# A change to a kernel

A Trainium2 kernel in Tile for eight cores. Each change is traced through the code before it is run; then its result is given, and at the end why.

## The inputs

From the reference program:

~~~python
D_MODEL = 2048
BATCH = 1
SEQ = 256
DEPTH = 1
GDN_HEADS = 8
GDN_DK = 128
GDN_DV = 128
GDN_CONV = 4
GDN_CHUNK = 64
FOX_HEADS = 8
FOX_DH = 128
FOX_BLOCK = 128
MEM_LEN = 256
MEM_HEADS = 4
MEM_DH = 256
D_FF = 4 * D_MODEL
N_BRANCH = 3
EPS = 1e-6
GDN_QK = GDN_HEADS * GDN_DK
GDN_V = GDN_HEADS * GDN_DV
GDN_QKV = 2 * GDN_QK + GDN_V
FOX_W = FOX_HEADS * FOX_DH
MEM_W = MEM_HEADS * MEM_DH
IN_SPLITS = (GDN_QKV, GDN_V, GDN_HEADS, GDN_HEADS, FOX_W, FOX_W, FOX_W, FOX_HEADS, MEM_W, N_BRANCH * D_MODEL)
D_IN = 2 * GDN_QK + 2 * GDN_V + 2 * GDN_HEADS + 3 * FOX_W + FOX_HEADS + MEM_W + N_BRANCH * D_MODEL
kernel_name = "hybrid_gdn_fox_memory_block"
_drawn_inputs = setup_float32
def setup_float32(seed: int = 0) -> dict:
    key = jax.random.key(0)
    ks = jax.random.split(key, 24)
    L, D = DEPTH, D_MODEL
    nrm = lambda k, shape, fan_in: jax.random.normal(k, shape, jnp.float32) * (fan_in ** -0.5)
    gain = lambda k, shape: 1.0 + 0.02 * jax.random.normal(k, shape, jnp.float32)
    a_log = jnp.log(jax.random.uniform(ks[5], (L, GDN_HEADS), jnp.float32, 1.0, 16.0))
    dt = jnp.exp(jax.random.uniform(ks[6], (L, GDN_HEADS), jnp.float32, np.log(1e-3), np.log(1e-1)))
    dt_bias = dt + jnp.log(-jnp.expm1(-dt))
    return {
        "x": jax.random.normal(ks[0], (BATCH, SEQ, D), jnp.float32),
        "mem": jax.random.normal(ks[1], (BATCH, MEM_LEN, D), jnp.float32),
        "g_mix": gain(ks[2], (L, D)),
        "w_in": nrm(ks[3], (L, D, D_IN), D),
        "conv_w": nrm(ks[4], (L, GDN_CONV, GDN_QKV), GDN_CONV),
        "a_log": a_log,
        "dt_bias": dt_bias,
        "gdn_norm_g": gain(ks[7], (L, GDN_DV)),
        "fox_b_f": jax.random.uniform(ks[8], (L, FOX_HEADS), jnp.float32, 1.0, 4.0),
        "fox_q_norm": gain(ks[9], (L, FOX_DH)),
        "fox_k_norm": gain(ks[10], (L, FOX_DH)),
        "g_mem": gain(ks[11], (L, D)),
        "w_mem_kv": nrm(ks[12], (L, D, 2 * MEM_W), D),
        "mem_q_norm": gain(ks[13], (L, MEM_DH)),
        "mem_k_norm": gain(ks[14], (L, MEM_DH)),
        "w_up_gdn": nrm(ks[15], (L, GDN_V, D), GDN_V),
        "w_up_fox": nrm(ks[16], (L, FOX_W, D), FOX_W),
        "w_up_mem": nrm(ks[17], (L, MEM_W, D), MEM_W),
        "w_out": nrm(ks[18], (L, D, D), D),
        "g_mlp": gain(ks[19], (L, D)),
        "w_ff1": nrm(ks[20], (L, D, D_FF), D),
        "w_ff2": nrm(ks[21], (L, D_FF, D), D_FF),
    }
def setup_float32(seed=0):
    import zlib
    import numpy as np
    out = dict(_drawn_inputs(seed))
    spreads = {}
    factors = {'g_mix': 4.197,
     'gdn_norm_g': 8.0,
     'fox_q_norm': 8.0,
     'fox_k_norm': 8.0,
     'g_mem': 8.0,
     'mem_q_norm': 8.0,
     'mem_k_norm': 8.0,
     'g_mlp': 3.354}
    for name, (base, spread) in spreads.items():
        noise = np.random.default_rng([zlib.crc32(name.encode()), seed]).standard_normal(out[name].shape)
        drawn = base * np.exp(spread * noise) if base else spread * noise
        out[name] = __import__('jax').numpy.asarray(drawn.astype(out[name].dtype))
    for name, factor in factors.items():
        out[name] = (out[name] * factor).astype(out[name].dtype)
    return out
def setup_inputs():
    return {k: jnp.asarray(v).astype(jnp.bfloat16) for k, v in setup_float32(0).items()}
~~~

## The kernel

This version passes the check below. Parts that the changes do not touch are left out, as marked.

~~~python
import numpy as np
import ml_dtypes
import concourse.bass as bass
from concourse import mybir
from concourse.replica_groups import get_hbm_peer
AF = mybir.ActivationFunctionType
ALU = mybir.AluOpType
AX = mybir.AxisListType
BF = mybir.dt.bfloat16
F32 = mybir.dt.float32
ALL = ("core_a", "core_b", "hbm")
EPS = 1e-6
def input_shard_spec():
    cols3 = (None, None, ALL)
    return {
        "g_mlp": (None, ALL),
        "a_log": (None, ALL), "dt_bias": (None, ALL), "fox_b_f": (None, ALL),
        "w_up_gdn": cols3, "w_up_fox": cols3, "w_up_mem": cols3,
        "w_out": cols3, "w_ff1": cols3,
        "w_ff2": (None, ALL, None),
    }
def _tables():
# ... lines 23 to 32 left out
    for l in range(7):
        w = 1 << l
        J, I = i[:, None], i[None, :]
        b[:, 3 + l] = (I // (2 * w) == J // (2 * w)) & ((I // w) % 2 == 1) & ((J // w) % 2 == 0)
    return f, b.astype(ml_dtypes.bfloat16)
def kernel(tc, ins, outs):
    nc = tc.nc
    V, S, G, T, D = nc.vector, nc.scalar, nc.gpsimd, nc.tensor, nc.sync
# ... lines 41 to 47 left out
    with tc.sbuf_pool(name="sb", bufs=1) as sb, tc.psum_pool(name="pb", bufs=3) as pb, \
            tc.psum_pool(name="pg", bufs=3) as pg, tc.psum_pool(name="po", bufs=2) as po:
        def st(shape, dt, name, **kw):
            return sb.tile(shape, dt, name=name, **kw)
        def big(name, shape=None, dt=F32):
            return pb.tile(shape or [128, 512], dt, name=name, tag="big")
        def chain(name, shape=None, dt=F32):
            return pg.tile(shape or [128, 512], dt, name=name, tag="chain")
        def small(name, shape=None, dt=F32):
            return po.tile(shape or [128, 512], dt, name=name, tag="small")
        loads = []
        def after(i, *prev):
            for p in prev:
                tc.add_manual_dep(i.ins, p.ins.name, dep_order, reason="order")
            return i
        win_n = [3]
        def row(*insts):
            for a, b in zip(insts, insts[1:]):
                after(b, a)
        def ld(out_, in_, hold=None):
            i = D.dma_start(out=out_, in_=in_).ins
            if hold is not None:
                tc.add_manual_dep(i, hold.ins.name, dep_sync, reason="hold")
            if loads:
                tc.add_manual_dep(i, loads[-1].name, dep_order, reason="load order")
            if len(loads) >= 5:
                tc.add_manual_dep(i, loads[-win_n[0]].name, dep_sync, reason="load window")
            loads.append(i)
        class Order:
            def __init__(self, eng):
                self.eng, self.last = eng, []
            def __getattr__(self, op):
                f = getattr(self.eng, op)
                def run(*a, **k):
                    i = after(f(*a, **k), *self.last)
                    self.last = [i]
                    return i
                return run
# ... lines 86 to 91 left out
        oth = 128 - own
        def rows_of(src, r0, n, c0, w):
            return src[bass.ds(r0, n), bass.ds(c0, w)].rearrange("(a p) f -> p a f", p=128)
        win, wkv = ins["w_in"][0], ins["w_mem_kv"][0]
        btab = st([128, 10, 128], BF, "btab")
# ... lines 97 to 106 left out
        S.dma_start(out=btab[:, 0:1, :], in_=btab_d[:, 0:1, :])
# ... lines 108 to 112 left out
        G.dma_start(out=rows[0][:], in_=gm3[bass.ds(gmine, 1024)].rearrange("(a f) -> a f", f=128))
        G.dma_start(out=rows[2][:], in_=ins["g_mem"][0][bass.ds(gmine, 1024)].rearrange("(a f) -> a f", f=128))
        G.dma_start(out=rowc[:],
                    in_=ins["conv_w"][0].rearrange("k (s f) -> k s f", s=3)[:, :, bass.ds(pidg * 128, 128)])
        hot = st([128, 8], F32, "hot")
        G.dma_start(out=hot[:], in_=eye_d[bass.ds(pidg, 1), :].to_broadcast([128, 8]))
        G.dma_start(out=rowb[0:1, :], in_=ins["gdn_norm_g"][:, :])
        G.dma_start(out=rowb[1:2, :], in_=ins["fox_q_norm"][:, :])
        G.dma_start(out=rowb[2:3, :], in_=ins["fox_k_norm"][:, :])
        G.dma_start(out=rowb[3:5, :], in_=ins["mem_q_norm"][0].rearrange("(a f) -> a f", f=128))
        G.dma_start(out=rowb[5:7, :], in_=ins["mem_k_norm"][0].rearrange("(a f) -> a f", f=128))
        G.dma_start(out=rowb[7:9, :], in_=ins["g_mlp"][0].rearrange("(a f) -> a f", f=128))
        G.dma_start(out=rows[1][:], in_=gm3[bass.ds(gtheirs, 1024)].rearrange("(a f) -> a f", f=128))
        for tt in range(2):
            ld(xt[0][:, tt, :], ins["x"][0, tt * 128:tt * 128 + 128, bass.ds(mine, 1024)])
        ld(Wqkv[:, :, 0, :], rows_of(win, mine, 1024, hp + 1024, 256))
        for o, c0, n in ((0, 4096, 16), (16, 7184, 8)):
            D.dma_start(out=w24[:, :, o:o + n],
                        in_=win[bass.ds(mine, 1024), c0:c0 + n].rearrange("(a p) f -> p a f", p=128))
        ld(Wqkv[:, :, 1, :], rows_of(win, mine, 1024, hp, 256))
        ld(Wqkv[:, :, 2, :], rows_of(win, mine, 1024, hp + 2048, 256))
        ld(ftab[:], ftab_d[:, :, :])
        ld(btab[:, 1:, :], btab_d[:, 1:, :])
        win_n[0] = 2
        Wm = st([128, 8, 3, 256], BF, "Wm", tag="wm")
        ld(Wm[:, :, 0, :], rows_of(win, mine, 1024, hp + 7192, 256))
        mt = st([128, 2, 1024], BF, "mt", tag="mt")
        ld(mt[:], ins["mem"][0][:, bass.ds(mine, 1024)].rearrange("(t p) f -> p t f", p=128))
        ld(Wm[:, :, 1, :], rows_of(wkv, mine, 1024, hp, 256))
        ld(Wm[:, :, 2, :], rows_of(wkv, mine, 1024, hp + 1024, 256))
        Wz = st([128, 8, 4, 256], BF, "Wz", tag="wz")
        for j, c0 in ((2, 3072), (3, 6160), (0, 4112), (1, 5136)):
            ld(Wz[:, :, j, :], rows_of(win, mine, 1024, hp + c0, 256))
        for tt in range(2):
            ld(xt[1][:, tt, :], ins["x"][0, tt * 128:tt * 128 + 128, bass.ds(theirs, 1024)])
        xs = st([128, 2, 256], BF, "xs")
        D.dma_start(out=xs[:], in_=ins["x"][0][:, bass.ds(pid * 256, 256)].rearrange("(t p) f -> p t f", p=128))
        Wg = [None] * 3
        win_n[0] = 2
        for b in (2, 0, 1):
            Wg[b] = st([128, 16, 256], BF, f"Wg{b}", tag=f"f{b}")
            for i, r0 in enumerate((mine, theirs)):
                ld(Wg[b][:, 8 * i:8 * i + 8, :], rows_of(win, r0, 1024, pid * 256 + (8216 + 2048 * b), 256))
        def load_ff1(j, tag):
            t = st([128, 8, 1024], BF, f"W1{j}", tag=tag)
            for i in range(4):
                r0 = 1024 * j + 256 * i
                ld(t[:, 2 * i:2 * i + 2, :], ins["w_ff1"][0, r0:r0 + 256, :].rearrange("(a p) f -> p a f", p=128))
            return t
        OT = [None] + [st([128, 8, 256], BF, f"OT{b}", tag=f"ot{b}") for b in (1, 2)]
        OA = [st([128, 8, 128], BF, f"OA{h}", tag=f"oa{h}") for h in range(2)]
        scR = st([128, 50], F32, "scR")
        kR = st([128, 256], BF, "kR")
        qvR = st([128, 2, 256], BF, "qvR")
        mR = st([128, 1024], F32, "mR", tag="mR")
        mvR = st([128, 258], F32, "mvR")
        YT = st([128, 2, 8, 256], BF, "YT")
        X2 = st([128, 2, 8, 256], BF, "X2")
        zvR = st([128, 2, 256], BF, "zvR")
        fR = st([128, 2, 256], F32, "fR", tag="fR")
        def collective(bufs, n):
            return tc.collective(replica_groups=[list(range(8))], shared_outs=[t[:] for t in bufs], sems=n)
        def gather(cc, sems, dst, src, a2a=False):
            sem = sems.pop(0)
            pat = dict(rearrange="R p S f -> S p R f") if a2a else dict(repeat="R p f -> S p R f")
            inc = cc.remote_dma_broadcast_einops(dst, src, remote_sem=sem, **pat)
            cc.wait_inc(sem, inc, acquire=[dst])
        sent = []
        def swap(cc, sems, pairs, ns=2500):
            use = [sems.pop(0) for _ in pairs]
            for arm in tc.SwitchCoreId([mybir.EngineType.Pool], n=128):
                p = get_hbm_peer(arm.pa)
                for sem, (dst, src) in zip(use, pairs):
                    sent[:] = [cc.remote_dma(dst, src, remote_sem=sem, pid=p.peer_pid, routing_id=p.peer_routing_id,
                                             dma_engine_mask=p.peer_dma_mask)]
            for sem, (dst, _) in zip(use, pairs):
                cc.wait_inc(sem, bin(p.peer_dma_mask).count("1"), acquire=[dst], expected_ns=ns)
        with collective([OT[1], OT[2], *OA, scR, kR, qvR, mR, mvR, zvR, fR, YT, X2], 16) as cc:
            sems = list(cc.sems)
            ones = st([128, 128], BF, "ones")
            V.memset(ones[:], 1.0)
            onesf = st([128, 128], F32, "onesf")
            V.memset(onesf[:], 1.0)
            cst = st([128, 8], F32, "cst")
            V.memset(cst[:, 0:4], -0.5)
            V.memset(cst[:, 4:8], 0.5)
            def powr(dst, src, scale, eps, e=-0.5):
                n = src.shape[-1]
                G.tensor_scalar(dst, src, scale, eps, op0=ALU.mult, op1=ALU.add)
                o = 0 if e < 0 else 4
                G.tensor_tensor(dst, dst, cst[:, o:o + n], op=ALU.pow)
            gx = st([128, 24], F32, "gx")
            warm = st([128, 512], BF, "warm", tag="ctv")
            V.memset(warm[:], 0.0)
            wp = small("wp")
            for _ in range(9):
                T.matmul(wp[:], lhsT=warm[:, 0:128], rhs=warm[:], start=True, stop=True)
            def gcols(src, dst, name):
                n = src.shape[0]
                ps = small("gp" + name, [128, n], BF)
                T.transpose(ps[:], src[:], btab[:n, 0, :n])
                V.tensor_copy(dst, ps[:])
            ev = [None, None, None]
            seq = []
            def transposed(src, dst, g0, name, first=(), dfirst=(), pool=chain, VE=V, SE=S):
                for i in range(2):
                    ps = pool(f"tp{name}{i}", [128, 4, 256], BF)
                    for kb in range(4):
                        for tt in range(2):
                            c = (4 * i + kb) * 128
                            ev[2] = after(T.transpose(ps[:, kb, tt * 128:tt * 128 + 128], src[:, tt, c:c + 128], ident), *first)
                    d = dst[:, 4 * i:4 * i + 4, :]
                    g = gx[:, g0 + 4 * i:g0 + 4 * i + 4]
                    for kb in range(4):
                        if i == 0:
                            ev[0] = after(VE.tensor_scalar(d[:, kb, :], ps[:, kb, :], g[:, kb:kb + 1], None, op0=ALU.mult), *dfirst)
                        else:
                            ev[1] = SE.activation(d[:, kb, :], ps[:, kb, :], AF.Copy, scale=g[:, kb:kb + 1])
            XT = st([128, 16, 256], BF, "XT", tag="xT")
            gcols(rows[0], gx[:, 0:8], "a")
            transposed(xt[0], XT[:, 0:8, :], 0, "x0")
            scS = st([128, 50], F32, "scS")
            junk = st([128, 1024], BF, "junk")
            jund = st([128, 1024], BF, "jund", tag="MT")
            after(S.activation(junk[:], xt[0][:, 0, :], AF.Square, accum_out=scS[:, 48:49]), ev[1])
            after(V.scalar_tensor_tensor(jund[:], xt[0][:, 1, :], 1.0, xt[0][:, 1, :], op0=ALU.mult, op1=ALU.mult,
                                         accum_out=scS[:, 49:50]), ev[0])
            pj = []
            def proj_t(j, off, ps):
                mms = [T.matmul(ps[:, :256], lhsT=Wqkv[:, kb, j, bass.ds(off, 128)], rhs=XT[:, kb, :],
                                start=kb == 0, stop=kb == 7) for kb in range(8)]
                if pj:
                    after(mms[0], *pj)
                pj[:] = [mms[-1]]
                return ps
            def add_t(ps, rec):
                return T.matmul(ps, lhsT=ident, rhs=rec, start=False, stop=True, skip_group_check=True)
            sc = small("sc", [128, 2, 24])
            for tt in range(2):
                for kb in range(8):
                    T.matmul(sc[:, tt, :], lhsT=XT[:, kb, tt * 128:tt * 128 + 128], rhs=w24[:, kb, :],
                             start=kb == 0, stop=kb == 7)
            V.tensor_copy(scS[:, 0:48], sc[:].rearrange("p t c -> p (t c)"))
            swap(cc, sems, [(scR[:], scS[:])])
            cw = small("cw", [128, 3, 4], BF)
            for j in range(3):
                T.transpose(cw[:, j, :], rowc[:, j, :], btab[:4, 0, :4])
            cwf = st([128, 12], BF, "cwf")
            V.tensor_copy(cwf[:], cw[:].rearrange("p a f -> p (a f)"))
            dw = st([128, 12, 128], BF, "dw")
            for j in (1, 0, 2):
                V.tensor_tensor(dw[:, 4 * j:4 * j + 4, :], btab[:, 0:1, :].to_broadcast([128, 4, 128]),
                                cwf[:, 4 * j:4 * j + 4].unsqueeze(2).to_broadcast([128, 4, 128]), op=ALU.mult)
            kS = st([128, 256], BF, "kS", tag="kS")
            S.copy(kS[:], proj_t(0, oth, chain("kP"))[:, :256])
            kps = proj_t(0, own, big("kps"))
            swap(cc, sems, [(kR[:], kS[:])])
            rst = st([128, 4], F32, "rst")
            V.tensor_tensor(rst[:, 0:2], scS[:, 48:50], scR[:, 48:50], op=ALU.add)
            V.tensor_scalar(rst[:, 0:2], rst[:, 0:2], 1.0 / 2048, EPS, op0=ALU.mult, op1=ALU.add)
            m2 = st([128, 4], F32, "m2")
            V.tensor_copy(m2[:, 0:2], rst[:, 0:2])
            em = st([128, 4], F32, "em")
            V.tensor_scalar(em[:, 0:2], m2[:, 0:2], EPS, None, op0=ALU.mult)
            S.activation(rst[:, 0:2], rst[:, 0:2], AF.Ln)
            rexp = S.activation(rst[:, 0:2], rst[:, 0:2], AF.Exp, scale=-0.5)
            rx, rm = rst[:, 0:2], rst[:, 2:4]
            qvS = st([128, 2, 256], BF, "qvS")
            after(S.copy(qvS[:, 0, :], proj_t(1, oth, chain("qP"))[:, :256]), rexp)
            swap(cc, sems, [(qvR[:, 0, :], qvS[:, 0, :])])
            qps = proj_t(1, own, big("qps"))
            vcp = S.copy(qvS[:, 1, :], proj_t(2, oth, chain("vP"))[:, :256])
            rbp = small("rbp", [128, 256])
            for tt in range(2):
                mm = T.matmul(rbp[:, tt * 128:tt * 128 + 128], lhsT=rst[:, tt:tt + 1].to_broadcast([128, 128]),
                              rhs=ftab[:, 0, :], start=True, stop=True)
                after(mm, *pj)
                pj[:] = [mm]
            ak = after(add_t(kps[:, :256], kR[:]), mm)
            pj[:] = [ak]
            vps = proj_t(2, own, big("vps"))
            vpl = pj[0]
            swap(cc, sems, [(qvR[:, 1, :], qvS[:, 1, :])])
            H = {}
            def conv_silu(ps, j, name):
                cp = st([128, 260], BF, "cp" + name)
                G.memset(cp[:, 0:3], 0.0)
                cpi = V.tensor_tensor(cp[:, 3:259], ps[:, :256], rbc[:], op=ALU.mult)
                c = (big if name == "v" else chain)("cv" + name)
                for i in range(4):
                    mm = T.matmul(c[:, :256], lhsT=dw[:, 4 * j + i, :], rhs=cp[:, i:i + 256], start=i == 0, stop=i == 3)
                    mm0 = mm if i == 0 else mm0
                t = st([128, 256], F32, "ct" + name, tag="ct" + name)
                ta = after(S.activation(t[:], c[:, :256], AF.Tanh, scale=0.5), bt)
                o = st([128, 256], BF, "cs" + name, tag="cs" + name)
                oi = V.scalar_tensor_tensor(o[:], t[:], 1.0, c[:, :256], op0=ALU.add, op1=ALU.mult)
                H[name] = (cpi, mm0, mm, ta, oi)
                return o
            rbc = st([128, 256], F32, "rbc")
            hbf = st([128, 3], F32, "hbf")
            V.tensor_copy(hbf[:], hb[:])
            hr = st([128, 2, 1], F32, "hr")
            V.tensor_scalar(hr[:, :, 0], rx, 0.5, None, op0=ALU.mult)
            s24 = st([128, 2, 3, 8], F32, "s24")
            V.tensor_tensor(s24[:].rearrange("p t c h -> p (t c h)"), scS[:, 0:48], scR[:, 0:48], op=ALU.add)
            V.tensor_tensor(s24[:].rearrange("p t c h -> p (t c) h"), s24[:].rearrange("p t c h -> p (t c) h"),
                            hot[:].unsqueeze(1).to_broadcast([128, 6, 8]), op=ALU.mult)
            s6 = st([128, 2, 3], F32, "s6")
            V.tensor_reduce(s6[:].rearrange("p t c -> p (t c)"), s24[:].rearrange("p t c h -> p (t c) h"), axis=AX.X, op=ALU.add)
            sv = st([128, 2, 3], F32, "sv")
            V.tensor_tensor(sv[:], s6[:], rx.unsqueeze(2).to_broadcast([128, 2, 3]), op=ALU.mult)
            beta = st([128, 2], F32, "beta")
            sp = st([128, 2, 2], F32, "sp")
            V.tensor_scalar(sp[:, :, 0], sv[:, :, 1], hbf[:, 1:2], None, op0=ALU.add)
            V.tensor_scalar(sp[:, :, 1], sv[:, :, 2], hbf[:, 2:3], -1.0, op0=ALU.add, op1=ALU.mult)
            ab = st([128, 2, 2], F32, "ab")
            abi = V.scalar_tensor_tensor(ab[:], sp[:], -1.0, sp[:], op0=ALU.mult, op1=ALU.max)
            after(V.tensor_copy(rbc[:], rbp[:]), abi)
            ea = st([128, 1], F32, "ea")
            S.activation(ea[:], hbf[:, 0:1], AF.Exp)
            S.activation(ab[:], ab[:], AF.Exp, scale=-1.0)
            lnv = S.activation(ab[:], ab[:], AF.Ln, bias=1.0)
            after(vcp, lnv)
            V.scalar_tensor_tensor(sp[:], sp[:], 0.0, ab[:], op0=ALU.max, op1=ALU.add)
            gd = st([128, 2], F32, "gd")
            gdi = V.tensor_scalar(gd[:], sp[:, :, 0], ea[:], -1.0, op0=ALU.mult, op1=ALU.mult)
            spf = sp[:, :, 1]
            bt = after(S.activation(beta[:], sv[:, :, 0], AF.Tanh, scale=0.5), lnv)
            V.tensor_scalar(beta[:], beta[:], 0.5, 0.5, op0=ALU.mult, op1=ALU.add)
            k2 = conv_silu(kps, 1, "k")
            Up = ftab[:, 1, :]
            gm = st([128, 2, 128], F32, "gm", tag="gm")
            for tt in range(2):
                gmi = after(V.tensor_scalar(gm[:, tt, :], ftab[:, 2, :], gd[:, tt:tt + 1], None, op0=ALU.mult), H["k"][0])
            aq = after(add_t(qps[:, :256], qvR[:, 0, :]), vpl, H["k"][2])
            dp = small("dp", [128, 3, 128])
            dp0 = T.matmul(dp[:, 0, :], lhsT=gm[:, 0, :], rhs=Up, start=True, stop=True)
            T.matmul(dp[:, 1, :], lhsT=gm[:, 1, :], rhs=Up, start=True, stop=True)
            T.matmul(dp[:, 2, :], lhsT=gm[:, 0, :], rhs=onesf[:], start=True, stop=False)
            dp3 = T.matmul(dp[:, 2, :], lhsT=gd[:, 1:2].to_broadcast([128, 128]), rhs=Up, start=False, stop=True)
            dte = st([128, 3, 128], F32, "dte")
            S.activation(dte[:], dp[:], AF.Exp)
            dts = st([128, 2, 128], F32, "dts")
            V.tensor_tensor(dts[:], dte[:, 0:2, :], btab[:, 1:2, :].to_broadcast([128, 2, 128]), op=ALU.mult)
            V.tensor_tensor(dte[:, 0:2, :], dte[:, 0:2, :], btab[:, 2:3, :].to_broadcast([128, 2, 128]), op=ALU.mult)
            mvS = st([128, 258], F32, "mvS")
            q2 = conv_silu(qps, 0, "q")
            row(H["k"][4], H["q"][0])
            row(gmi, H["k"][4])
            seq[:] = [vpl]
            nq = st([128, 4], F32, "nq")
            r2b = st([128, 2], F32, "r2b")
            eq = st([128, 2], F32, "eq")
            prods, sqi = [], []
            for idx, a in ((0, k2), (2, q2)):
                sq = st([128, 256], BF, f"sq{idx}", tag=f"sq{idx}")
                sqi.append(S.activation(sq[:], a[:], AF.Square))
                nqk = small(f"nqk{idx}", [128, 2])
                for tt in range(2):
                    T.matmul(nqk[:, tt:tt + 1], lhsT=sq[:, tt * 128:tt * 128 + 128], rhs=ones[:, 0:1], start=True, stop=True)
                V.tensor_scalar(nq[:, idx:idx + 2], nqk[:], 4 * EPS, None, op0=ALU.add)
                if idx == 0:
                    V.reciprocal(r2b[:], nq[:, 0:2])
                    V.tensor_tensor(r2b[:], r2b[:], beta[:], op=ALU.mult)
                else:
                    V.tensor_scalar(eq[:], nq[:, 2:4], 128.0 * EPS, None, op0=ALU.mult)
                ps = chain(f"kk{idx}", [128, 3, 128])
                T.matmul(ps[:, 0, :], lhsT=k2[:, 0:128], rhs=a[:, 0:128], start=True, stop=True)
                T.matmul(ps[:, 1, :], lhsT=k2[:, 128:256], rhs=a[:, 128:256], start=True, stop=True)
                T.matmul(ps[:, 2, :], lhsT=k2[:, 0:128], rhs=a[:, 128:256], start=True, stop=True)
                prods.append(ps)
                if idx == 0:
                    MT = st([128, 8, 256], BF, "MT", tag="MT")
                    gcols(rows[2], gx[:, 16:24], "m")
                    transposed(mt, MT[:], 16, "m")
            kk, kq = prods
            CT = [st([128, 128], BF, f"CT{tt}") for tt in range(2)]
            for tt in range(2):
                cti = V.scalar_tensor_tensor(CT[tt][:], kk[:, tt, :], r2b[:, tt:tt + 1], dts[:, tt, :], op0=ALU.mult, op1=ALU.mult)
            BT = st([128, 128], BF, "BT")
            PT = st([128, 3, 128], BF, "PT")
            V.scalar_tensor_tensor(BT[:], kk[:, 2, :], r2b[:, 0:1], dte[:, 2, :], op0=ALU.mult, op1=ALU.mult)
            for tt in range(2):
                V.scalar_tensor_tensor(PT[:, tt, :], kq[:, tt, :], r2b[:, tt:tt + 1], dte[:, tt, :], op0=ALU.mult, op1=ALU.mult)
            V.scalar_tensor_tensor(PT[:, 2, :], kq[:, 2, :], r2b[:, 0:1], dte[:, 2, :], op0=ALU.mult, op1=ALU.mult)
            mS = st([128, 1024], F32, "mS", tag="xt0")
            def proj_n(act, rhs, n, tt, ps, chained=True, first=True):
                for kb in range(8):
                    mm = T.matmul(ps[:, :n], lhsT=act[:, kb, tt * 128:tt * 128 + 128], rhs=rhs(kb), start=kb == 0 and first, stop=kb == 7,
                                  skip_group_check=not first)
                    if kb == 0 and seq:
                        after(mm, seq[0])
                if chained:
                    seq[:] = [mm]
                return ps
            def mem_qk(w, act):
                ps = big(f"mqk{w}")
                for tt in range(2):
                    proj_n(act, lambda kb: Wm[:, kb, w, :], 256, tt, ps[:, tt * 256:tt * 256 + 256])
                d = mS[:, 512 * w:512 * w + 512]
                S.copy(d[:, 0:256], ps[:, 0:256])
                V.tensor_copy(d[:, 256:512], ps[:, 256:512])
            mem_qk(0, XT)
            Cm = [[None, None] for _ in range(7)]
            for l in range(7):
                for tt in range(2):
                    m = st([128, 128], BF, f"Cm{l}{tt}")
                    (V if l < 3 else G).tensor_tensor(m[:], CT[tt][:], btab[:, 3 + l, :], op=ALU.mult)
                    Cm[l][tt] = m
            TA = [None, None]
            for tt in range(2):
                u0 = chain(f"u0{tt}", [128, 128], BF)
                T.transpose(u0[:], Cm[0][tt][:], ident)
                TA[tt] = st([128, 2, 128], BF, f"TA{tt}")
                V.tensor_tensor(TA[tt][:, 0, :], ident, u0[:], op=ALU.subtract)
                V.tensor_tensor(TA[tt][:, 1, :], ident, Cm[0][tt][:], op=ALU.subtract)
            for l in range(1, 7):
                for tt in range(2):
                    t = TA[tt]
                    ps = chain(f"lv{l}{tt}", [128, 3, 128])
                    T.matmul(ps[:, 2, :], lhsT=Cm[l][tt][:], rhs=t[:, 0, :], start=True, stop=True)
                    U = st([128, 128], BF, f"U{l}{tt}", tag=f"U{tt}", bufs=2)
                    S.copy(U[:], ps[:, 2, :])
                    if l < 6:
                        T.matmul(ps[:, 0, :], lhsT=t[:, 1, :], rhs=U[:], start=True, stop=True)
                    T.matmul(ps[:, 1, :], lhsT=U[:], rhs=t[:, 1, :], start=True, stop=True)
                    n = st([128, 2, 128], BF, f"TN{l}{tt}", tag=f"TN{tt}", bufs=2)
                    lo = 0 if l < 6 else 1
                    V.tensor_tensor(n[:, lo:, :], t[:, lo:, :], ps[:, lo:2, :], op=ALU.subtract)
                    TA[tt] = n
            add_t(vps[:, :256], qvR[:, 1, :])
            v2 = conv_silu(vps, 2, "v")
            rinv = st([128, 2], F32, "rinv")
            powr(rinv[:], nq[:, 0:2], 0.25, 0.0, e=0.5)
            vtp = small("vtp", [128, 2, 128], BF)
            for tt in range(2):
                T.transpose(vtp[:, tt, :], v2[:, tt * 128:tt * 128 + 128], ident)
            Vr = st([128, 2, 128], BF, "Vr")
            for tt in range(2):
                V.tensor_scalar(Vr[:, tt, :], vtp[:, tt, :], rinv[:, tt:tt + 1], None, op0=ALU.mult)
            Z = st([128, 2, 128], BF, "Z")
            z0 = chain("z0", [128, 128])
            T.matmul(z0[:], lhsT=TA[0][:, 1, :], rhs=Vr[:, 0, :], start=True, stop=True)
            V.tensor_copy(Z[:, 0, :], z0[:])
            bz = chain("bz", [128, 128])
            T.matmul(bz[:], lhsT=BT[:], rhs=Z[:, 0, :], start=True, stop=True)
            R1 = st([128, 128], BF, "R1")
            V.tensor_tensor(R1[:], Vr[:, 1, :], bz[:], op=ALU.subtract)
            z1 = chain("z1", [128, 128])
            T.matmul(z1[:], lhsT=TA[1][:, 1, :], rhs=R1[:], start=True, stop=True)
            V.tensor_copy(Z[:, 1, :], z1[:])
            gc = st([128, 9], F32, "gc")
            gcols(rowb, gc[:], "r")
            gqk = st([128, 1], F32, "gqk")
            V.tensor_scalar(gqk[:], gc[:, 1:2], gc[:, 2:3], 128.0 ** -0.5, op0=ALU.mult, op1=ALU.mult)
            gmm = st([128, 2], F32, "gmm")
            V.tensor_tensor(gmm[:], gc[:, 3:5], gc[:, 5:7], op=ALU.mult)
            V.tensor_scalar(gmm[:], gmm[:], 256.0 ** -0.5, None, op0=ALU.mult)
            mem_qk(1, MT)
            after(S.activation(junk[:], mt[:, 0, :], AF.Square, accum_out=mvS[:, 256:257]), sqi[1])
            jum = st([128, 1024], BF, "jum", tag="wo")
            after(V.scalar_tensor_tensor(jum[:], mt[:, 1, :], 1.0, mt[:, 1, :], op0=ALU.mult, op1=ALU.mult, accum_out=mvS[:, 257:258]), cti)
            ps = big("mvP")
            for tt in range(2):
                proj_n(MT, lambda kb: Wm[:, kb, 2, bass.ds(oth, 128)], 128, tt, ps[:, tt * 128:tt * 128 + 128])
            S.copy(mvS[:, 0:256], ps[:, 0:256])
            ps = big("mvO")
            for tt in range(2):
                proj_n(MT, lambda kb: Wm[:, kb, 2, bass.ds(own, 128)], 128, tt, ps[:, tt * 128:tt * 128 + 128])
            mvo = st([128, 256], F32, "mvo")
            V.tensor_copy(mvo[:], ps[:, 0:256])
            swap(cc, sems, [(mR[:], mS[:]), (mvR[:], mvS[:])])
            fp = small("fp", [128, 3, 128])
            T.matmul(fp[:, 0, :], lhsT=spf[:, 0:1].to_broadcast([128, 128]), rhs=Up, start=True, stop=True)
            T.matmul(fp[:, 2, :], lhsT=spf[:, 0:1].to_broadcast([128, 128]), rhs=onesf[:], start=True, stop=False)
            T.matmul(fp[:, 2, :], lhsT=spf[:, 1:2].to_broadcast([128, 128]), rhs=Up, start=False, stop=True)
            fb = st([128, 3, 128], F32, "fb")
            V.tensor_tensor(fb[:, 0, :], fp[:, 0, :], ftab[:, 3, :], op=ALU.add)
            V.tensor_copy(fb[:, 1, :], fp[:, 0, :])
            V.tensor_tensor(fb[:, 2, :], fp[:, 2, :], ftab[:, 3, :], op=ALU.add)
            zvS = st([128, 2, 256], BF, "zvS")
            fS = st([128, 2, 256], F32, "fS", tag="mt")
            def pe(i):
                after(i, *seq)
                seq[:] = [i]
            def TM(*a, **k):
                pe(T.matmul(*a, **k))
            def TT(*a):
                pe(T.transpose(*a))
            def pool(i):
                after(i, *sent)
                sent[:] = [i]
            for js, dst, rec in ((0, fS, fR), (2, zvS, zvR)):
                ps = big(f"pP{js}")
                for tt in range(2):
                    c = slice(tt * 256, tt * 256 + 256)
                    proj_n(XT, lambda kb: Wz[:, kb, js:js + 2, bass.ds(oth, 128)], 256, tt, ps[:, c])
                    S.copy(dst[:, tt, :], ps[:, c])
                swap(cc, sems, [(rec[:], dst[:])])
            fO, zO = chain("fO"), chain("zO")
            for js, ps in ((0, fO), (2, zO)):
                for tt in range(2):
                    proj_n(XT, lambda kb: Wz[:, kb, js:js + 2, bass.ds(own, 128)], 256, tt, ps[:, tt * 256:tt * 256 + 256], first=tt == 0)
            VV, SS = Order(V), Order(S)
            def softmax(lgs, name):
                out_, sms = [], []
                for i, lg in enumerate(lgs):
                    n = lg.shape[-1]
                    mx = st([128, 1], F32, f"mx{name}{i}")
                    VV.tensor_reduce(mx[:], lg, axis=AX.X, op=ALU.max, negate=True)
                    e = st([128, n], F32, f"e{name}{i}", tag="ef1" if name == "f" else f"em{i}", bufs=1)
                    sm = st([128, 1], F32, f"sm{name}{i}")
                    SS.activation(e[:], lg, AF.Exp, bias=mx[:], accum_out=sm[:])
                    sms.append((e, sm))
                    if name == "f":
# ... lines 528 to 531 left out
            def finish(x, name, out_):
                e, sm = x
                VV.reciprocal(sm[:], sm[:])
                p = st([128, e.shape[-1]], BF, "p" + name)
                SS.activation(p[:], e[:], AF.Copy, scale=sm[:])
                out_.append(p)
            gt, gps = {}, {}
            def gate(b, cb, lo=0, hi=16):
                if lo == 0:
                    gps[b, cb] = big(f"g{b}{cb}")
                for kb in range(lo, hi):
                    TM(gps[b, cb][:, :256], lhsT=Wg[b][:, kb, cb * 128:cb * 128 + 128], rhs=XT[:, kb, :], start=kb == 0, stop=kb == 15)
            def gate_out(b, cb):
                p = st([128, 256], F32, f"gp{b}{cb}", tag=("ctk", "ctq")[cb])
                VV.tensor_tensor(p[:], gps[b, cb][:, :256], rbc[:], op=ALU.mult)
                t = st([128, 256], BF, f"gt{b}{cb}")
                SS.activation(t[:], p[:], AF.Tanh, scale=0.5)
                gt[b, cb] = t
            ost = st([128, 2], F32, "ost")
            orr = st([128, 2], F32, "orr")
            oas = []
            def delta_stat(tt):
                oa = chain(f"oa{tt}", [128, 128])
                if tt == 0:
                    TM(oa[:], lhsT=PT[:, 0, :], rhs=Z[:, 0, :], start=True, stop=True)
                else:
                    TM(oa[:], lhsT=PT[:, 2, :], rhs=Z[:, 0, :], start=True, stop=False)
                    TM(oa[:], lhsT=PT[:, 1, :], rhs=Z[:, 1, :], start=False, stop=True)
                oas.append(oa)
                c = slice(tt, tt + 1)
                SS.activation(junk[:, :128], oa[:], AF.Square, accum_out=ost[:, c])
                VV.scalar_tensor_tensor(ost[:, c], ost[:, c], 1.0 / 128, eq[:, c], op0=ALU.mult, op1=ALU.add)
                pool(G.tensor_tensor(orr[:, c], ost[:, c], cst[:, 0:1], op=ALU.pow))
            mst = st([128, 4], F32, "mst")
            mraw = mS[:, 0:1024].rearrange("p (a f) -> p a f", a=4)
# ... lines 567 to 575 left out
            VV.scalar_tensor_tensor(mr[:], mst[:], 1.0 / 256, em[:], op0=ALU.mult, op1=ALU.add)
            pool(G.tensor_tensor(mr[:], mr[:], cst[:, 0:4], op=ALU.pow))
            fst = st([128, 2, 2], F32, "fst")
            fraw = []
# ... lines 580 to 586 left out
            VV.scalar_tensor_tensor(fr[:], fst[:], 1.0 / 128, em[:, 0:2].unsqueeze(2).to_broadcast([128, 2, 2]),
                                    op0=ALU.mult, op1=ALU.add)
            pool(G.tensor_tensor(fr[:].rearrange("p a b -> p (a b)"), fr[:].rearrange("p a b -> p (a b)"), cst[:, 0:4], op=ALU.pow))
            mns = []
            for i in range(4):
# ... lines 592 to 594 left out
            gcols(rows[1], gx[:, 8:16], "b")
            transposed(xt[1], XT[:, 8:16, :], 8, "x1", seq, pool=big, VE=VV, SE=SS)
            seq[:] = [ev[2]]
            mT = []
            for w in range(2):
# ... lines 600 to 604 left out
                if w == 0:
                    for h in range(2):
                        VV.tensor_scalar(t[:, h, :], tp[:, h, :], gmm[:, h:h + 1], None, op0=ALU.mult)
                else:
                    SS.copy(t[:], tp[:])
                mT.append(t)
# ... lines 611 to 613 left out
            delta_stat(1)
            pool(G.tensor_tensor(rm, m2[:, 2:4], cst[:, 0:2], op=ALU.pow))
            gate(2, 0)
            fns = []
            for tt in range(2):
                fn = st([128, 2, 128], BF, f"fn{tt}")
                for j in range(2):
                    SS.activation(fn[:, j, :], fraw[tt][:, 128 * j:128 * j + 128], AF.Copy, scale=fr[:, tt, j:j + 1])
                fns.append(fn)
            lps = []
# ... lines 624 to 629 left out
            for tt in range(2):
                ps = zO[:, tt * 256:tt * 256 + 256]
                t = st([128, 128], F32, f"zt{tt}")
                SS.activation(t[:], ps[:, 0:128], AF.Tanh, scale=hr[:, tt, :])
                z = st([128, 128], F32, f"zz{tt}")
                SS.activation(z[:], ps[:, 0:128], AF.Copy, scale=hr[:, tt, :])
                VV.scalar_tensor_tensor(z[:], t[:], 1.0, z[:], op0=ALU.add, op1=ALU.mult)
                zs.append(z)
# ... lines 638 to 655 left out
            for tt in range(2):
                n = 128 * (tt + 1)
                lp = lp2[:, tt:2 * tt + 1, :].rearrange("p a f -> p (a f)")
                TM(lp, lhsT=fqT[:, tt * 128:tt * 128 + 128], rhs=fkT[:, :n], start=True, stop=True)
            for tt in range(2):
                n = 128 * (tt + 1)
# ... lines 662 to 669 left out
            for tt in range(2):
                oaT = st([128, 128], BF, f"oaT{tt}")
                SS.activation(oaT[:], otp[:, tt, :], AF.Copy, scale=gc[:, 0:1])
                gather(cc, sems, OA[tt][:], oaT[:])
            fps = softmax(lgs, "f")
# ... lines 675 to 682 left out
            for tt in range(2):
                v = st([128, 128], BF, f"Vf{tt}")
                SS.activation(v[:], zO[:, tt * 256 + 128:tt * 256 + 256], AF.Copy, scale=rx[:, tt:tt + 1])
                Vf.append(v)
            va = st([128, 256], F32, "va", tag="gm")
            VV.tensor_tensor(va[:], mvo[:], mvR[:, 0:256], op=ALU.add)
            for tt in range(2):
                v = st([128, 128], BF, f"Vm{tt}")
                SS.activation(v[:], va[:, tt * 128:tt * 128 + 128], AF.Copy, scale=rm[:, tt:tt + 1])
                Vm.append(v)
            gate_out(2, 1)
# ... lines 694 to 709 left out
            fo = small("fo", [128, 256])
            TM(fo[:, 0:128], lhsT=Vf[0][:], rhs=fPT[:, 0, :], start=True, stop=True)
            TM(fo[:, 128:256], lhsT=Vf[0][:], rhs=fPT[:, 1, :], start=True, stop=False)
            TM(fo[:, 128:256], lhsT=Vf[1][:], rhs=fPT[:, 2, :], start=False, stop=True)
            obT = st([128, 256], BF, "obT", tag="obT")
            SS.copy(obT[:], fo[:])
# ... lines 716 to 737 left out
            for h in range(2):
                acc.append(st([128, 2, 128], F32, f"ya{h}", tag=("ctk", "ctv")[h]))
                tmp.append(st([128, 2, 128], F32, f"yt{h}", tag=("ctq", "gm")[h]))
            for b, h in ((2, 0), (0, 0), (1, 0), (2, 1), (0, 1), (1, 1)):
                hs = slice(h * 128, h * 128 + 128)
                ps = big(f"u{b}{h}")
                for cb in range(2):
                    for k in range(8):
                        T.matmul(ps[:, cb * 128:cb * 128 + 128], lhsT=Wu[b][:, k, cb * 128:cb * 128 + 128],
                                 rhs=OT[b][:, k, hs] if b else OA[h][:, k, :], start=k == 0, stop=k == 7)
                for cb in range(2):
                    V.scalar_tensor_tensor((acc if b == 2 else tmp)[h][:, cb, :], gt[b, cb][:, hs], 1.0,
                                           ps[:, cb * 128:cb * 128 + 128], op0=ALU.add, op1=ALU.mult)
                if b == 0:
                    V.tensor_tensor(acc[h][:], acc[h][:], tmp[h][:], op=ALU.add)
                if b == 1:
                    yb = st([128, 2, 128], BF, f"yb{h}", tag=("csk", "csq")[h])
                    V.tensor_tensor(yb[:], acc[h][:], tmp[h][:], op=ALU.add)
                    gather(cc, sems, YT[:, h], yb[:].rearrange("p a f -> p (a f)"))
            x2 = st([128, 2, 2, 128], F32, "x2", tag="mt")
            sqp = small("sqp", [128, 2])
            for h in range(2):
# ... lines 760 to 783 left out
        PR = st([128, 4096], BF, "PR", tag="wo")
        FO = [st([128, 8, n], BF, f"FO{i}", tag=t) for i, (t, n) in enumerate((("ot1", 128), ("MT", 128), ("ot2", 128), ("xt1", 64), ("zvR", 64)))]
        with collective([SQr, PR, *FO], 12) as cc:
# ... lines 787 to 798 left out
            HT = [st([128, 8, 128], BF, f"HT{h}", tag=f"oa{h}") for h in range(2)]
# ... lines 800 to 813 left out
            VO = Order(V)
# ... lines 815 to 818 left out
            def ff2(n):
                h, c, w = groups[n]
                pbf = st([128, 8, w], BF, f"pbf{n}", tag=("xt0", "mR")[n % 2])
                pbs.append(pbf)
                for i in range(2):
                    ps = big(f"f2{n}{i}")
                    for j in range(8):
                        rhs = W2[j // 2][:, j % 2, :].rearrange("p (s f) -> p s f", s=8)[:, 4 * i:4 * i + 4, c:c + w]
                        T.matmul(ps[:, 0:4 * w], lhsT=HT[h][:, j, :], rhs=rhs, start=j == 0, stop=j == 7)
                    d = pbf[:, 4 * i:4 * i + 4, :].rearrange("p a f -> p (a f)")
                    S.copy(d, ps[:, 0:4 * w])
            def exchange(n):
                gather(cc, sems, parts[n], pbs[n][:], a2a=True)
            def reduce(n):
                h, c, w = groups[n]
                s = st([128, w], F32, f"sm{n}", tag="sm", bufs=2)
                VO.tensor_reduce(s[:], parts[n].rearrange("p r f -> p f r"), axis=AX.X, op=ALU.add)
                VO.scalar_tensor_tensor(fin[h][:, c:c + w], s[:], rr2[:, h:h + 1], x2n[:, h, c:c + w],
                                        op0=ALU.mult, op1=ALU.add)
            spans = [(0, 0, 128), (0, 128, 128), (1, 0, 128), (1, 128, 64), (1, 192, 64)]
            def store(k):
                h, lo, w = spans[k]
                gather(cc, sems, FO[k][:], fin[h][:, lo:lo + w])
                D.dma_start(out=orows[h, :, :, lo:lo + w], in_=FO[k][:])
# ... lines 843 to 866 left out
~~~

## The check

Each version is built for the chip and then run in the instruction-level simulator with its race detector on. The run must end, and the outputs must be finite and agree with the reference within bounds. A version can fail by a data race, a semaphore race, a deadlock, NaN or inf, wrong values, a read of memory that it has not written, or a refusal by the build. The simulator fills memory that was never written with NaN and refuses most reads of bytes that still belong to an earlier tile. Tile gives a tile its slot at its first write; tiles of one tag take their slots in the order in which the code first writes them, while other ready work may be reordered; a deadlock over slots is found when the kernel is built.

## Change 1, to the kernel above

~~~diff
--- before.py
+++ after.py
@@ -196,11 +196,6 @@
             cst = st([128, 8], F32, "cst")
             V.memset(cst[:, 0:4], -0.5)
             V.memset(cst[:, 4:8], 0.5)
-            def powr(dst, src, scale, eps, e=-0.5):
-                n = src.shape[-1]
-                G.tensor_scalar(dst, src, scale, eps, op0=ALU.mult, op1=ALU.add)
-                o = 0 if e < 0 else 4
-                G.tensor_tensor(dst, dst, cst[:, o:o + n], op=ALU.pow)
             gx = st([128, 24], F32, "gx")
             warm = st([128, 512], BF, "warm", tag="ctv")
             V.memset(warm[:], 0.0)
@@ -338,28 +333,29 @@
             gdi = V.tensor_scalar(gd[:], sp[:, :, 0], ea[:], -1.0, op0=ALU.mult, op1=ALU.mult)
             spf = sp[:, :, 1]
             bt = after(S.activation(beta[:], sv[:, :, 0], AF.Tanh, scale=0.5), lnv)
-            V.tensor_scalar(beta[:], beta[:], 0.5, 0.5, op0=ALU.mult, op1=ALU.add)
+            bti = V.tensor_scalar(beta[:], beta[:], 0.5, 0.5, op0=ALU.mult, op1=ALU.add)
             k2 = conv_silu(kps, 1, "k")
+            row(vpl, H["k"][1])
+            row(gdi, H["k"][0], bti)
             Up = ftab[:, 1, :]
             gm = st([128, 2, 128], F32, "gm", tag="gm")
             for tt in range(2):
                 gmi = after(V.tensor_scalar(gm[:, tt, :], ftab[:, 2, :], gd[:, tt:tt + 1], None, op0=ALU.mult), H["k"][0])
             aq = after(add_t(qps[:, :256], qvR[:, 0, :]), vpl, H["k"][2])
             dp = small("dp", [128, 3, 128])
-            dp0 = T.matmul(dp[:, 0, :], lhsT=gm[:, 0, :], rhs=Up, start=True, stop=True)
+            dp0 = after(T.matmul(dp[:, 0, :], lhsT=gm[:, 0, :], rhs=Up, start=True, stop=True), aq)
             T.matmul(dp[:, 1, :], lhsT=gm[:, 1, :], rhs=Up, start=True, stop=True)
             T.matmul(dp[:, 2, :], lhsT=gm[:, 0, :], rhs=onesf[:], start=True, stop=False)
             dp3 = T.matmul(dp[:, 2, :], lhsT=gd[:, 1:2].to_broadcast([128, 128]), rhs=Up, start=False, stop=True)
             dte = st([128, 3, 128], F32, "dte")
-            S.activation(dte[:], dp[:], AF.Exp)
+            dtx = S.activation(dte[:], dp[:], AF.Exp)
             dts = st([128, 2, 128], F32, "dts")
             V.tensor_tensor(dts[:], dte[:, 0:2, :], btab[:, 1:2, :].to_broadcast([128, 2, 128]), op=ALU.mult)
             V.tensor_tensor(dte[:, 0:2, :], dte[:, 0:2, :], btab[:, 2:3, :].to_broadcast([128, 2, 128]), op=ALU.mult)
             mvS = st([128, 258], F32, "mvS")
             q2 = conv_silu(qps, 0, "q")
             row(H["k"][4], H["q"][0])
-            row(gmi, H["k"][4])
-            seq[:] = [vpl]
+            row(gmi, bti, H["q"][0], H["k"][4])
             nq = st([128, 4], F32, "nq")
             r2b = st([128, 2], F32, "r2b")
             eq = st([128, 2], F32, "eq")
@@ -377,14 +373,17 @@
                 else:
                     V.tensor_scalar(eq[:], nq[:, 2:4], 128.0 * EPS, None, op0=ALU.mult)
                 ps = chain(f"kk{idx}", [128, 3, 128])
-                T.matmul(ps[:, 0, :], lhsT=k2[:, 0:128], rhs=a[:, 0:128], start=True, stop=True)
+                after(T.matmul(ps[:, 0, :], lhsT=k2[:, 0:128], rhs=a[:, 0:128], start=True, stop=True), dp3)
                 T.matmul(ps[:, 1, :], lhsT=k2[:, 128:256], rhs=a[:, 128:256], start=True, stop=True)
-                T.matmul(ps[:, 2, :], lhsT=k2[:, 0:128], rhs=a[:, 128:256], start=True, stop=True)
+                kl = T.matmul(ps[:, 2, :], lhsT=k2[:, 0:128], rhs=a[:, 128:256], start=True, stop=True)
                 prods.append(ps)
                 if idx == 0:
+                    row(kl, H["q"][1])
+                    row(sqi[0], dtx, H["q"][3])
+                    seq[:] = [H["q"][2]]
                     MT = st([128, 8, 256], BF, "MT", tag="MT")
                     gcols(rows[2], gx[:, 16:24], "m")
-                    transposed(mt, MT[:], 16, "m")
+                    transposed(mt, MT[:], 16, "m", [H["q"][2]])
             kk, kq = prods
             CT = [st([128, 128], BF, f"CT{tt}") for tt in range(2)]
             for tt in range(2):
@@ -443,7 +442,8 @@
             add_t(vps[:, :256], qvR[:, 1, :])
             v2 = conv_silu(vps, 2, "v")
             rinv = st([128, 2], F32, "rinv")
-            powr(rinv[:], nq[:, 0:2], 0.25, 0.0, e=0.5)
+            after(G.tensor_scalar(rinv[:], nq[:, 0:2], 0.25, None, op0=ALU.mult), *sent)
+            G.tensor_tensor(rinv[:], rinv[:], cst[:, 4:6], op=ALU.pow)
             vtp = small("vtp", [128, 2, 128], BF)
             for tt in range(2):
                 T.transpose(vtp[:, tt, :], v2[:, tt * 128:tt * 128 + 128], ident)
~~~

### Trace

1. Hunks in order.
 - (a) `powr` is removed.
 - (b) The beta affine is named `bti`; `row(vpl, H["k"][1])` and `row(gdi, H["k"][0], bti)` are added. `dp0` is put after `aq`, and the exp of `dp` is named `dtx`.
 - (c) `row(gmi, H["k"][4])` becomes `row(gmi, bti, H["q"][0], H["k"][4])`, and `seq[:] = [vpl]` is dropped.
 - (d) The first `kk` matmul goes after `dp3` and the last is named `kl`. For idx 0, `row(kl, H["q"][1])`, `row(sqi[0], dtx, H["q"][3])` and a new `seq` are added, and the `mt` transposes are held behind `H["q"][2]`.
 - (e) `rinv` is computed by two direct GpSimd calls, the first placed after `*sent`.
 No shape, bank count, semaphore or tag is altered; only (e) alters an operation.

2. Meaning of the edges. `after(i, *prev)` calls `tc.add_manual_dep(i.ins, p.ins.name, dep_order, ...)`, so `i` comes after each `p`. `row` runs `for a, b in zip(insts, insts[1:]): after(b, a)`, so each argument comes after the one to its left. `conv_silu` stores `H[name] = (cpi, mm0, mm, ta, oi)`: index 0 is the VectorE scaling of `ps` into `cp`, 1 the first convolution matmul, 2 the last, 3 the tanh, 4 the final VectorE product that writes `o`.

3. Hunk (a). Is `powr` called elsewhere in the printed code? Its only printed call is the `rinv` one, which (e) replaces. The omitted ranges cannot be checked for another call; the other printed pow uses call `G.tensor_tensor` directly. `cst` keeps its memsets. Nothing follows from the printed lines.

4. Hunk (b), first row: `vpl` before the first k convolution matmul. Could `vpl` need that matmul? `vpl` is `pj[0]` after `proj_t(2, own, big("vps"))`, whose first matmul follows `ak`. `ak` needs `kR` and the last `rbp` matmul. The big tag holds `kps`, `qps`, `vps` in three slots, so `vps` needs no release by the k convolution. No loop here.

5. Hunk (b), second row: `gdi` → k cpi → `bti`. `gdi` needs `sp` and `ea`; k cpi needs `kps` after `ak`, and `rbc`. `bti` needs `bt`, which follows `lnv`. None of these waits for `bti`. `dp0` after `aq`: `aq` follows `vpl` and the k convolution's last matmul, and needs `qvR`; it does not read `dp`. This hunk closes on these lines.

6. Hunk (c). The line above the changed one is a context line and remains: `row(H["k"][4], H["q"][0])`. By step 2 it gives: q cpi comes after k oi. The new line `row(gmi, bti, H["q"][0], H["k"][4])` expands to three pairs: `after(bti, gmi)`, `after(q cpi, bti)`, `after(k oi, q cpi)`. The third pair says: k oi comes after q cpi.

7. Do both rows refer to the same two instructions? `H["k"]` is assigned once, at `k2 = conv_silu(kps, 1, "k")`; `H["q"]` once, at `q2 = conv_silu(qps, 0, "q")`. Both calls stand above both rows, and no printed line rebinds either entry in between. The pair is therefore k oi (`scalar_tensor_tensor` into `csk`) and q cpi (`tensor_tensor` into `cpq`), with one edge in each direction.

8. Might one edge be dropped because it points against trace order? k oi is traced before q cpi, so `after(k oi, q cpi)` points to a later instruction. The code already uses such edges: `after(vcp, lnv)` holds the earlier-written copy `vcp` behind the later-written `lnv`, and the old `row(gmi, H["k"][4])` held k oi behind the later `gmi`. Manual edges of that direction are thus honoured by design. Reading the direction of `add_manual_dep` the other way round reverses both edges and leaves the same two-node cycle.

9. Could the order class make the cycle harmless? `dep_order` is defined in an omitted line; its use in `after` for queue order suggests an ordering edge without a semaphore. Both instructions are on VectorE, and the Trainium skill describes that engine's queue as strict FIFO, so one must be placed before the other. The scheduler can place neither: k oi waits for q cpi and q cpi waits for k oi. No data value or timing enters.

10. Consequences: k oi writes `k2`, so the square `sqi[0]`, all the `kk` matmuls and everything after them also never become ready.

11. Hunk (d). A further suspicion: `row(kl, H["q"][1])` puts the first q convolution matmul after all three `kk0` matmuls. The q convolution writes `chain("cvq")`; `kk0` is `chain("kk0")`, written later in the code. Tiles of one tag are first written in code order, so `kk0`'s first write must follow `cvq`'s first write, which is that same q matmul. This is a second loop: q mm0 after `kl`, `kl` after `kk0`'s first write, that write after q mm0. It rests on the slot rule, whereas step 6 rests on explicit edges alone.

12. Rest of (d). `row(sqi[0], dtx, H["q"][3])` orders the ScalarE square of `k2`, the exp of `dp`, then the q tanh. `dtx` holds its small slot until then; `nqk0` can take the slot of `rbp`, which the copy into `rbc` frees. No extra loop there. The `mt` transposes behind q's last matmul inherit the blockage of step 11.

13. Hunk (e). `G.tensor_scalar(rinv[:], nq[:, 0:2], 0.25, None, op0=ALU.mult)` reads SBUF only, as GpSimd must; `nq` 0:2 is written in the idx 0 trip. `cst[:, 4:6]` holds 0.5 and is two wide, like `rinv`. `sent` holds the last issued remote DMA of an earlier swap, so the edge points backward. The dropped `+ 0.0` changes no value.

14. Weighing. The certain fault on every schedule is the two-node cycle between `H["k"][4]` and `H["q"][0]`, met when scheduling reaches the delta-net convolutions. The chain-slot loop has the same effect. Values and memory never come into play, so a deadlock, most likely found while the kernel is built, is the forecast.

Verdict before the run: it deadlocks (chance of passing: 2 in 100).

### Result

The version deadlocked.

~~~text
concourse.bass_interp.DeadlockException: Deadlock detected!
Tile Wut_2201 (needed by I-2202, InstDMACopy from kernel.py::68) is waiting for a slot of tag 'wm' of pool 'sb' (bufs=1); all of that tag's slots are held by Wm_150.
If the tiles on a line above must be live at the same time, raise bufs= for their tag or give some of them another tag.
Core 0, ins I-904, InstTensorScalarPtr from kernel.py::303 deadlocked waiting for instruction I-922, InstTensorTensor from kernel.py::295 to start in instruction I-904
Core 0, ins I-915, InstActivation from kernel.py::351 deadlocked waiting for instruction I-936, InstActivation from kernel.py::365 to start in instruction I-915
Core 0, ins I-917, InstTensorTensor from kernel.py::353 deadlocked waiting for instruction I-915, InstActivation from kernel.py::351 to complete in instruction I-917
Core 0, ins I-918, InstTensorTensor from kernel.py::354 deadlocked waiting for instruction I-917, InstTensorTensor from kernel.py::353 to complete in instruction I-918
Core 0, ins I-918, InstTensorTensor from kernel.py::354 deadlocked waiting for instruction I-915, InstActivation from kernel.py::351 to complete in instruction I-918
Core 0, ins I-922, InstTensorTensor from kernel.py::295 deadlocked waiting for instruction I-904, InstTensorScalarPtr from kernel.py::303 to start in instruction I-922
Core 0, ins I-924, InstMatmult from kernel.py::298 deadlocked waiting for instruction I-922, InstTensorTensor from kernel.py::295 to complete in instruction I-924
Core 0, ins I-924, InstMatmult from kernel.py::298 deadlocked waiting for instruction I-946, InstMatmult from kernel.py::378 to start in instruction I-924
Core 0, ins I-925, InstMatmult from kernel.py::298 deadlocked waiting for instruction I-922, InstTensorTensor from kernel.py::295 to complete in instruction I-925
Core 0, ins I-925, InstMatmult from kernel.py::298 deadlocked waiting fo
~~~

## Trying a fix

Step 6 found it: I-904 (line 303, k's product) and I-922 (line 295, q's scaling) await each other's start. I-924's wait on I-946 is the `kl` edge of step 11's second loop; moving `cvq` to `big` keeps that edge. The `wm` slot line is a consequence.

~~~diff
--- before.py
+++ after.py
@@ -294,5 +294,5 @@
                 G.memset(cp[:, 0:3], 0.0)
                 cpi = V.tensor_tensor(cp[:, 3:259], ps[:, :256], rbc[:], op=ALU.mult)
-                c = (big if name == "v" else chain)("cv" + name)
+                c = (chain if name == "k" else big)("cv" + name)
                 for i in range(4):
                     mm = T.matmul(c[:, :256], lhsT=dw[:, 4 * j + i, :], rhs=cp[:, i:i + 256], start=i == 0, stop=i == 3)
@@ -355,5 +355,4 @@
             mvS = st([128, 258], F32, "mvS")
             q2 = conv_silu(qps, 0, "q")
-            row(H["k"][4], H["q"][0])
             row(gmi, bti, H["q"][0], H["k"][4])
             nq = st([128, 4], F32, "nq")
~~~

Only q scaling before k product remains, and `kk0` no longer follows `cvq` in one tag. `cvq` can take the slot of `kps`, freed by k's scaling; `mqk0` takes that of `qps`, and `cvv` that of `cvq` after q's product. Both pools keep three slots and no PSUM bank is added. The remaining risk is a loop through left-out lines or a later hidden fault; the printed edges show none. Chance of passing: 87 in 100.

The patched version passed the check.

The run confirms that the patched version is free of both loops; neither edit was run alone, and the patched version was not run on a chip. It cures the fault and keeps the edges that the change added; the old edge from k's product to q's scaling goes. `cvq` now takes a `big` slot. Dropping `row(kl, H["q"][1])` was another place to mend the second loop.

## Why change 1 failed

`row` makes each instruction follow the one to its left, a rule read from the code, and two opposite edges between one pair leave neither placeable. Before the change `row(gmi, H["k"][4])` stood beside the old row, so nothing opposed it. The second rule is the check's: tiles of one tag are first written in code order, so the `cvq` matmul could not follow `kk0` within tag "chain"; before the change no printed edge asked that.

On a chip. The build stops while the instructions are being ordered, so no program exists and nothing reaches a chip.

The trace in hindsight. The forecast was right. Steps 6 and 7 decided it: expanding the new `row` into three pairs and showing that both rows name the same two instructions.

Step 9 rested on the left-out `dep_order`; the message settles its doubt, since the ordering edges do block. Step 3 could not exclude a `powr` call in left-out lines; the patched version also lacks `powr` and passed, so no left-out line that ran calls it.

Step 11's second loop is half printed: the wait on `kl` shows, but the wait of `kl` itself is cut off. The patched version has neither loop. Step 11's loop acting alone was not run.

To carry over. When a change adds or lengthens an ordering chain such as `row`, expand it into pairs and look for a path that leads back from the later instruction of each pair to the earlier one, through manual edges, data waits or slot waits; the shortest such path is the reverse edge, as here. Also check each new edge against the first-write order of pool tags, as with `kl` and the "chain" tag here.
